# Tail of the down projection: the gain multiply of c22 moved from Pool to Vector, with the waits of the final output stage reworked

A Trainium2 kernel in raw Bass, reviewed for correctness before it was run.

## The reference

~~~python
import math
import jax, jax.numpy as jnp
from jax import lax
import numpy as np
D_MODEL = 1024
BATCH = 1
SEQ = 512
DEPTH = 1
HEAD_DIM = 64
ATTN_WIDTH = D_MODEL // 2
ATTN_HEADS = ATTN_WIDTH // HEAD_DIM
MOBA_BLOCK = 256
MOBA_TOPK = 3
Q_CHUNK = 64
POOL_WIDTH = D_MODEL // 4
POOL_WINDOWS = (2, 4, 8, 16)
POOL_GROUPS = len(POOL_WINDOWS)
POOL_GROUP_DIM = POOL_WIDTH // POOL_GROUPS
CONV_WIDTH = D_MODEL // 4
CONV_KERNEL = 31
N_BRANCHES = 3
D_FF = -(-8 * D_MODEL // (3 * 256)) * 256
REL_BUCKETS = 32
REL_MAX_DIST = 128
EPS = 1e-6
NEG = -1e30
IN_WIDTH = 3 * ATTN_WIDTH + POOL_WIDTH + 2 * CONV_WIDTH + N_BRANCHES * D_MODEL
IN_SPLITS = [ATTN_WIDTH, 2 * ATTN_WIDTH, 3 * ATTN_WIDTH,
             3 * ATTN_WIDTH + POOL_WIDTH,
             3 * ATTN_WIDTH + POOL_WIDTH + 2 * CONV_WIDTH]
kernel_name = "hybrid_gated_moba_pool_conv_block"
def rms_norm(x, g):
    xf = x.astype(jnp.float32)
    y = xf * lax.rsqrt(jnp.mean(xf * xf, axis=-1, keepdims=True) + EPS)
    return (y * g.astype(jnp.float32)).astype(x.dtype)
def t5_bucket(rel):
    n = jnp.maximum(rel, 0)
    max_exact = REL_BUCKETS // 2
    nf = jnp.maximum(n, 1).astype(jnp.float32)
    large = max_exact + (jnp.log(nf / max_exact) / math.log(REL_MAX_DIST / max_exact)
                         * (REL_BUCKETS - max_exact)).astype(jnp.int32)
    large = jnp.minimum(large, REL_BUCKETS - 1)
    return jnp.where(n < max_exact, n, large)
def moba_attention(q, k, v, rel_bias):
    B, H, S, dh = q.shape
    n_blocks = -(-S // MOBA_BLOCK)
    s_pad = n_blocks * MOBA_BLOCK
    pad = ((0, 0), (0, 0), (0, s_pad - S), (0, 0))
    q, k, v = jnp.pad(q, pad), jnp.pad(k, pad), jnp.pad(v, pad)
    k_blocks = k.reshape(B, H, n_blocks, MOBA_BLOCK, dh)
    v_blocks = v.reshape(B, H, n_blocks, MOBA_BLOCK, dh)
    k_mean = jnp.mean(k_blocks.astype(jnp.float32), axis=3)
    n_sel = min(MOBA_TOPK, n_blocks)
    scale = HEAD_DIM ** -0.5
    table_t = rel_bias.T.astype(jnp.float32)
    b_ix = jnp.arange(B)[:, None, None, None]
    h_ix = jnp.arange(H)[None, :, None, None]
    offs = jnp.arange(MOBA_BLOCK)
    blk_ids = jnp.arange(n_blocks)
    def chunk(start):
        blk = start // MOBA_BLOCK
        qf = lax.dynamic_slice_in_dim(q, start, Q_CHUNK, axis=2).astype(jnp.float32)
        q_pos = start + jnp.arange(Q_CHUNK)
        gate = jnp.einsum('bhqd,bhnd->bhqn', qf, k_mean)
        gate = jnp.where(blk_ids < blk, gate, -jnp.inf)
        _, idx = lax.top_k(gate, n_sel)
        sel_ok = idx < blk
        k_sel = k_blocks[b_ix, h_ix, idx].astype(jnp.float32)
        v_sel = v_blocks[b_ix, h_ix, idx].astype(jnp.float32)
        k_pos_sel = idx[..., None] * MOBA_BLOCK + offs
        bias_sel = table_t[h_ix[..., None], t5_bucket(q_pos[:, None, None] - k_pos_sel)]
        logit_sel = jnp.einsum('bhqd,bhqjkd->bhqjk', qf, k_sel) * scale + bias_sel
        logit_sel = jnp.where(sel_ok[..., None], logit_sel, NEG)
        own_start = blk * MOBA_BLOCK
        k_own = lax.dynamic_slice_in_dim(k, own_start, MOBA_BLOCK, axis=2).astype(jnp.float32)
        v_own = lax.dynamic_slice_in_dim(v, own_start, MOBA_BLOCK, axis=2).astype(jnp.float32)
        rel_own = q_pos[:, None] - (own_start + offs)[None, :]
        bias_own = table_t[:, t5_bucket(rel_own)]
        logit_own = jnp.einsum('bhqd,bhkd->bhqk', qf, k_own) * scale + bias_own
        logit_own = jnp.where(rel_own >= 0, logit_own, NEG)
        logits = jnp.concatenate(
            [logit_sel.reshape(B, H, Q_CHUNK, n_sel * MOBA_BLOCK), logit_own], axis=-1)
        probs = jax.nn.softmax(logits, axis=-1)
        p_sel = probs[..., :n_sel * MOBA_BLOCK].reshape(B, H, Q_CHUNK, n_sel, MOBA_BLOCK)
        p_own = probs[..., n_sel * MOBA_BLOCK:]
        out = (jnp.einsum('bhqjk,bhqjkd->bhqd', p_sel, v_sel)
               + jnp.einsum('bhqk,bhkd->bhqd', p_own, v_own))
        return out.astype(q.dtype)
    starts = jnp.arange(0, s_pad, Q_CHUNK, dtype=jnp.int32)
    outs = lax.map(chunk, starts)
    out = outs.transpose(1, 2, 0, 3, 4).reshape(B, H, s_pad, dh)
    return out[:, :, :S]
def pool_mixer(u, w_group, scale):
    B, S, C = u.shape
    uf = u.astype(jnp.float32)
    cs = jnp.cumsum(uf, axis=1)
    t = jnp.arange(1, S + 1, dtype=jnp.float32)[:, None]
    parts = []
    for g, w in enumerate(POOL_WINDOWS):
        sl = slice(g * POOL_GROUP_DIM, (g + 1) * POOL_GROUP_DIM)
        c = cs[..., sl]
        lag = jnp.pad(c, ((0, 0), (w, 0), (0, 0)))[:, :S]
        parts.append((c - lag) / jnp.minimum(t, float(w)) - uf[..., sl])
    d = jnp.stack(parts, axis=2)
    y = jnp.einsum('bsgc,gcd->bsgd', d, w_group.astype(jnp.float32)).reshape(B, S, C)
    return (y * scale.astype(jnp.float32)).astype(u.dtype)
def conv_module(u_glu, w_dw, b_dw, ln_g, ln_b):
    a, gt = jnp.split(u_glu, 2, axis=-1)
    u = a * jax.nn.sigmoid(gt)
    y = lax.conv_general_dilated(
        u, w_dw[:, None, :].astype(u.dtype), window_strides=(1,),
        padding=[(CONV_KERNEL - 1, 0)], dimension_numbers=('NWC', 'WIO', 'NWC'),
        feature_group_count=CONV_WIDTH) + b_dw
    yf = y.astype(jnp.float32)
    mu = jnp.mean(yf, axis=-1, keepdims=True)
    var = jnp.mean(jnp.square(yf - mu), axis=-1, keepdims=True)
    yn = (yf - mu) * lax.rsqrt(var + EPS) * ln_g + ln_b
    return jax.nn.silu(yn).astype(u.dtype)
def setup_inputs(seed: int = 0) -> dict:
    key = jax.random.key(seed)
    ks = jax.random.split(key, 20)
    def nrm(k, shape, s):
        return jax.random.normal(k, shape, jnp.float32) * s
    gd = POOL_GROUP_DIM
    return {
        "x": nrm(ks[0], (BATCH, SEQ, D_MODEL), 1.0),
        "pre_mix_g": 1.0 + nrm(ks[1], (DEPTH, D_MODEL), 0.1),
        "w_in": nrm(ks[2], (DEPTH, D_MODEL, IN_WIDTH), D_MODEL ** -0.5),
        "b_gate": nrm(ks[3], (DEPTH, N_BRANCHES * D_MODEL), 0.1),
        "w_attn_o": nrm(ks[4], (DEPTH, ATTN_WIDTH, D_MODEL), ATTN_WIDTH ** -0.5),
        "rel_bias": nrm(ks[5], (REL_BUCKETS, ATTN_HEADS), 0.5),
        "w_pool_g": nrm(ks[6], (DEPTH, POOL_GROUPS, gd, gd), gd ** -0.5),
        "pool_scale": 1.0 + nrm(ks[7], (DEPTH, POOL_WIDTH), 0.1),
        "w_pool_o": nrm(ks[8], (DEPTH, POOL_WIDTH, D_MODEL), POOL_WIDTH ** -0.5),
        "w_dw": nrm(ks[9], (DEPTH, CONV_KERNEL, CONV_WIDTH), CONV_KERNEL ** -0.5),
        "b_dw": nrm(ks[10], (DEPTH, CONV_WIDTH), 0.02),
        "conv_ln_g": 1.0 + nrm(ks[11], (DEPTH, CONV_WIDTH), 0.1),
        "conv_ln_b": nrm(ks[12], (DEPTH, CONV_WIDTH), 0.02),
        "w_conv_o": nrm(ks[13], (DEPTH, CONV_WIDTH, D_MODEL), CONV_WIDTH ** -0.5),
        "w_out": nrm(ks[14], (DEPTH, D_MODEL, D_MODEL), D_MODEL ** -0.5),
        "post_mix_g": 1.0 + nrm(ks[15], (DEPTH, D_MODEL), 0.1),
        "pre_ffn_g": 1.0 + nrm(ks[16], (DEPTH, D_MODEL), 0.1),
        "w_ffn_in": nrm(ks[17], (DEPTH, D_MODEL, 2 * D_FF), D_MODEL ** -0.5),
        "w_ffn_out": nrm(ks[18], (DEPTH, D_FF, D_MODEL), D_FF ** -0.5),
        "post_ffn_g": 1.0 + nrm(ks[19], (DEPTH, D_MODEL), 0.1),
    }
def reference(x, pre_mix_g, w_in, b_gate, w_attn_o, rel_bias, w_pool_g, pool_scale,
              w_pool_o, w_dw, b_dw, conv_ln_g, conv_ln_b, w_conv_o, w_out, post_mix_g,
              pre_ffn_g, w_ffn_in, w_ffn_out, post_ffn_g):
    B, S, D = x.shape
    for l in range(DEPTH):
        h = rms_norm(x, pre_mix_g[l])
        proj = h @ w_in[l]
        q, k, v, u_pool, u_conv, g_logits = jnp.split(proj, IN_SPLITS, axis=-1)
        def heads(t):
            return t.reshape(B, S, ATTN_HEADS, HEAD_DIM).transpose(0, 2, 1, 3)
        attn = moba_attention(heads(q), heads(k), heads(v), rel_bias)
        attn = attn.transpose(0, 2, 1, 3).reshape(B, S, ATTN_WIDTH) @ w_attn_o[l]
        pool = pool_mixer(u_pool, w_pool_g[l], pool_scale[l]) @ w_pool_o[l]
        conv = conv_module(u_conv, w_dw[l], b_dw[l], conv_ln_g[l], conv_ln_b[l]) @ w_conv_o[l]
        gates = jax.nn.sigmoid(g_logits + b_gate[l]).reshape(B, S, N_BRANCHES, D)
        merged = gates[:, :, 0] * attn + gates[:, :, 1] * pool + gates[:, :, 2] * conv
        x = x + rms_norm(merged @ w_out[l], post_mix_g[l])
        h = rms_norm(x, pre_ffn_g[l])
        gt, up = jnp.split(h @ w_ffn_in[l], 2, axis=-1)
        f = (jax.nn.silu(gt) * up) @ w_ffn_out[l]
        x = x + rms_norm(f, post_ffn_g[l])
    return x
_drawn_inputs = setup_inputs
def setup_inputs(seed=0):
    import zlib
    import numpy as np
    out = dict(_drawn_inputs(seed))
    spreads = {}
    factors = {'b_dw': 2.787, 'conv_ln_b': 6.365}
    for name, (base, spread) in spreads.items():
        noise = np.random.default_rng([zlib.crc32(name.encode()), seed]).standard_normal(out[name].shape)
        drawn = base * np.exp(spread * noise) if base else spread * noise
        out[name] = __import__('jax').numpy.asarray(drawn.astype(out[name].dtype))
    for name, factor in factors.items():
        out[name] = (out[name] * factor).astype(out[name].dtype)
    return out
~~~

## The kernel before

This version passed the check below.

Parts that the change does not touch are left out, as marked.

~~~python
import math
from contextlib import ExitStack
import numpy as np
import concourse.bass as bass
from concourse import mybir
F32 = mybir.dt.float32
F32R = mybir.dt.float32r
BF16 = mybir.dt.bfloat16
ALU = mybir.AluOpType
ACT = mybir.ActivationFunctionType
P = 128
SEQ = 512
D_MODEL = 1024
DFF = 2816
TOK = SEQ // P
KT = D_MODEL // P
PAIRS = 4
HEAD = 64
ATT = 512
GATES = 3 * KT
COL_Q, COL_K, COL_V, COL_POOL = 0, ATT, 2 * ATT, 3 * ATT
COL_CONV = COL_POOL + 256
COL_GATE = COL_CONV + 512
CONV_K = 31
CONV_PAD = 32
POOL_PAD = 16
EPS = 1e-6
BIAS_LEN = 640
MASKED = -1e30
FIRST_UNITS = 6
PAIR_UNITS = 9
U_MIX = FIRST_UNITS + PAIRS * PAIR_UNITS
U_OUT = U_MIX + KT
U_FF = U_OUT + 8
FF_TILES = DFF // P
FF_PLAIN = 2
U_DOWN = U_FF + 2 * FF_PLAIN
FF_PAIRS = FF_TILES - FF_PLAIN
FF_HALF = FF_TILES // 2
RING = 3
TOK_HALF = SEQ // 2
K_HALF = KT // 2
GROUPS = 4
PRODUCTS = 7
PR_P1, PR_P5, PR_P6, PR_P3, PR_P7, PR_P2, PR_P4 = range(1, PRODUCTS + 1)
PAIR_BANKS = [(6, 2, 7), (3, 4, 5)]
DOWN_STEPS = 7 * FF_HALF
DOWN_UNITS = (DOWN_STEPS + 1) // 2
PH_P1, PH_P2, PH_P4, PH_P6, PH_P7, PH_P5, PH_P3 = range(7)
DOWN_BANKS = [(0, 1), (2, 3), (6, 7), (0, 1), (4, 5), (0, 1), (0, 1)]
DOWN_FIRST = (PH_P1, PH_P2, PH_P4, PH_P7)
PIECES = (FF_HALF + 1) // 2
SUM_S3, SUM_S2, SUM_S1, SUM_S4 = range(4)
COMB_CHUNKS = (FF_HALF + 1) // 2
COMB_STEPS = 8 * COMB_CHUNKS
def down_steps(n):
    return [divmod(q, FF_HALF) for q in range(2 * n, min(2 * n + 2, DOWN_STEPS))]
def down_loads(n):
    steps = down_steps(n)
    if len(steps) == 2 and steps[0][0] == steps[1][0]:
        return [(steps[0][0], steps[0][1], 0, 2)]
    return [(ph, k, i, 1) for i, (ph, k) in enumerate(steps)]
def down_raw_count(n):
    return 16 * ((U_DOWN + n % RING) // RING) + 16 * sum(len(down_loads(m)) for m in range(n % RING, n + 1, RING))
def down_split_count(n):
    return sum(len(down_loads(m)) for m in range(n + 1))
C11_MADE, C21_PART, C21_MADE, C22_MADE = 26, 28, 30, 35
def sum_count(which, k, count):
    return which * PIECES + (k + count - 1) // 2 + 1
# ... lines 70 to 73 left out
V_PRE, V_GATE, V_PSCALE, V_BDW, V_LNG, V_LNB, V_DW = 0, 8, 32, 34, 36, 38, 40
V_LEN = 40 + 2 * CONV_K
C_RATIO, C_INV = 0, 32
C_LEN = 34
HEAD_ROWS = (slice(0, HEAD), slice(HEAD, P))
def in_ring(u):
    return u if u < U_OUT else u - 8
def build(nc, x, w_in, w_branch, w_out, w_ffn_in, w_ffn_out, vecs, post_mix_g, pre_ffn_g, post_ffn_g,
          rel_bias, w_pool_g, pool_const, out):
    comb = nc.dram_tensor("comb", (4, FF_HALF * P, SEQ), F32, kind="Internal").ap()
    bias_scratch = nc.dram_tensor("bias_scratch", (2 * PAIRS, BIAS_LEN), F32, kind="Internal").ap()
# ... lines 85 to 123 left out
    x1 = at("x1", 180, [TOK, D_MODEL])
    gain = at("gain", 196, [D_MODEL])
    junk = at("junk", 200, [D_MODEL], BF16)
    xn = at("xn", 100, [2, D_MODEL])
# ... lines 128 to 144 left out
    s_lo = at("s_lo", 154, [RING, 2, TOK_HALF], F32R)
    c11 = at("c11", 36, [2, SEQ])
    c22 = at("c22", 40, [2, SEQ])
    c12 = at("c12", 44, [2, SEQ])
    c21 = at("c21", 48, [2, SEQ])
    s3 = at("s3", 52, [FF_HALF, TOK_HALF])
    s2 = at("s2", 63, [FF_HALF, TOK_HALF])
# ... lines 152 to 163 left out
    row_sum = at("row_sum", 207.28125, [8])
    row_inv = at("row_inv", 207.3125, [8])
    stat = at("stat", 207.34375, [96])
    spare = at("spare", 207.75, [8])
    with ExitStack() as ctx:
        bank = [ctx.enter_context(nc.psum_tensor(f"bank{i}", [P, SEQ], F32)) for i in range(8)]
        def sem(name):
            return ctx.enter_context(nc.semaphore(name))
        raw_full = [sem(f"raw_full{i}") for i in range(RING)]
        x_full = [sem(f"x_full{i}") for i in range(TOK)]
        x1_full = [sem("x1_full0"), sem("x1_full1")]
        gain_full, vec_full, tab_full, pool_w_full = (
            sem("gain_full"), sem("vec_full"), sem("tab_full"), sem("pool_w_full"))
        bias_stored, bias_full, out_stored = sem("bias_stored"), sem("bias_full"), sem("out_stored")
        hi_done, lo_done, unit_done = sem("hi_done"), sem("lo_done"), sem("unit_done")
        ident_done, prep_done, pads_done, pool_w_split = (
            sem("ident_done"), sem("prep_done"), sem("pads_done"), sem("pool_w_split"))
        bias_filled, bias_spread = sem("bias_filled"), sem("bias_spread")
        sq_done, pool_tick, rstd_done, xn_done, xt_done = (
            sem("sq_done"), sem("pool_tick"), sem("rstd_done"), sem("xn_done"), sem("xt_done"))
        h_hi_done, h_lo_done = sem("h_hi_done"), sem("h_lo_done")
        const_full, low_rest_done, eps_put = sem("const_full"), sem("low_rest_done"), sem("eps_put")
        acc_act, acc_dve, qk_hi, k_zeroed = sem("acc_act"), sem("acc_dve"), sem("qk_hi"), sem("k_zeroed")
        s_full, s_read, exp_done, inv_done, p_ready = (
            sem("s_full"), sem("s_read"), sem("exp_done"), sem("inv_done"), sem("p_ready"))
        t_full, t_hi, t_read = sem("t_full"), sem("t_hi"), sem("t_read")
        vo_full, vo_hi, vo_read = sem("vo_full"), sem("vo_hi"), sem("vo_read")
        o_moved, o_summed = sem("o_moved"), sem("o_summed")
        conv_step, ln_act, ln_dve, ln_mm, ln_rstd, d_done, br_split, br_mm, br_act, br_ready = (
            sem("conv_step"), sem("ln_act"), sem("ln_dve"), sem("ln_mm"), sem("ln_rstd"), sem("d_done"),
            sem("br_split"), sem("br_mm"), sem("br_act"), sem("br_ready"))
        sums_done, sums_scaled = sem("sums_done"), sem("sums_scaled")
        mix_read, mix_part, mix_sum, m_hi, m_lo = sem("mix_read"), sem("mix_part"), sem("mix_sum"), sem("m_hi"), sem("m_lo")
        d0_full, d1_full, yg_done, x1_done, h2_hi, h2_lo, xt2_done = (
            sem("d0_full"), sem("d1_full"), sem("yg_done"), sem("x1_done"), sem("h2_hi"), sem("h2_lo"),
            sem("xt2_done"))
        silu_done, u_read = sem("silu_done"), sem("u_read")
        x_rebuilt, x12_moved, t_made, t_hi_done, t_lo_done = sem("x_rebuilt"), sem("x12_moved"), sem("t_made"), sem("t_hi_done"), sem("t_lo_done")
        pair_full = [sem("pair_full0"), sem("pair_full1")]
        w_summed, last_summed, blk_hi_done, blk_lo_done, prod_done = (
            sem("w_summed"), sem("last_summed"), sem("blk_hi_done"), sem("blk_lo_done"), sem("prod_done"))
        part_moved, u22_done, g_sum_done = sem("part_moved"), sem("u22_done"), sem("g_sum_done")
        u4_full, y1_full, c_gained, y_gained, out_ready = (
            sem("u4_full"), sem("y1_full"), sem("c_gained"), sem("y_gained"), sem("out_ready"))
        comb_step = [sem("comb_step0"), sem("comb_step1")]
        f_summed, s_hi_done, s_lo_done, p_moved, c_made = (
            sem("f_summed"), sem("s_hi_done"), sem("s_lo_done"), sem("p_moved"), sem("c_made"))
        block = ctx.enter_context(nc.Block())
        x_tiles = x[0].rearrange("(t p) d -> p t d", p=P)
        w_dn_k = w_ffn_out[0].rearrange("(k p) n -> p k n", p=P)
        comb_k = [comb[i].rearrange("(k p) n -> p k n", p=P) for i in range(4)]
        def whole(tile):
            return tile
        def k2(tile):
            return tile.rearrange("p (k c) -> p k c", k=2)
        def pair_unit_freed(p, j):
            if j < 2:
                return acc_dve, 2 + 2 * p + j + 1
            return acc_act, 4 + 7 * p + (j - 2) + 1
        FIRST_FREED = [(acc_act, 1), (acc_dve, 1), (acc_act, 2), (acc_dve, 2), (acc_act, 3), (acc_act, 4)]
        @block.sync
        def _(sp):
            def load(u, slot, src, view):
                if not (isinstance(u, int) and u < RING):
                    sp.wait_ge(lo_done, u - RING + 1)
                sp.dma_start(view(raw[:, slot, :]), src).then_inc(raw_full[slot], 16)
            for t in range(TOK):
                sp.dma_start(x_tok[:, t, 0:D_MODEL], x[0, t * P:(t + 1) * P, :]).then_inc(x_full[t], 16)
            first = [COL_CONV + 256, COL_CONV, COL_CONV + 384, COL_CONV + 128, COL_POOL, COL_POOL + 128]
            for u, col in enumerate(first):
                if u in (RING, RING + 1):
                    sp.wait_ge(low_rest_done, u - RING + 1)
                load(u, u % RING, w_in[col // P], whole)
                if u == RING + 1:
                    sp.wait_ge(bias_spread, 32)
                    sp.dma_start(bias_scratch, bias_vec[0:8, :]).then_inc(bias_stored, 16)
                if u == 0:
                    sp.dma_start(vec[:, :], vecs).then_inc(vec_full, 16)
                if u == 2:
                    sp.dma_start(table[0:8, :], rel_bias).then_inc(tab_full, 16)
                    sp.dma_start(const[:, :], pool_const).then_inc(const_full, 16)
                    sp.wait_ge(prep_done, 1)
                    for g in range(4):
                        r0, c = (g % 2) * 64, g // 2
                        sp.dma_start(pool_w[r0:r0 + 64, c, r0:r0 + 64], w_pool_g[0, g]).then_inc(pool_w_full, 16)
            def pair_loads(p):
                for j in range(PAIR_UNITS):
                    tile = [COL_Q, COL_K, COL_V][j] // P + p if j < 3 else COL_GATE // P + 6 * p + (j - 3)
                    load(FIRST_UNITS + PAIR_UNITS * p + j, j % RING,
# ... lines 253 to 265 left out
            for n in range(8):
                u = U_OUT + n
                half, kp = n // 4, n % 4
                load(u, u % RING, w_out[half, kp], whole)
                if n == 7:
                    sp.wait_ge(m_lo, KT)
                    sp.dma_start(gain[:, :], bass.AP(post_mix_g.tensor, 0, [[0, P], [1, D_MODEL]])).then_inc(gain_full, 16)
                    sp.dma_start(gain_ffn[:, :], bass.AP(pre_ffn_g.tensor, 0, [[0, P], [1, D_MODEL]])).then_inc(gain_full, 16)
                    sp.dma_start(x1[:, 2:4, :], x_tiles[:, 2:4, :]).then_inc(x1_full[1], 16)
            def ff_load(e, slot):
# ... lines 276 to 304 left out
            for n in range(DOWN_UNITS):
# ... lines 306 to 311 left out
                if n == 3:
                    sp.dma_start(gain[:, :], bass.AP(post_ffn_g.tensor, 0, [[0, P], [1, D_MODEL]])).then_inc(gain_full, 16)
                if n == 5:
                    for chain in range(2):
                        sp.wait_ge(comb_step[chain], 16 * COMB_STEPS // 2)
                for ph, k, i, count in down_loads(n):
                    sp.dma_start(k2(raw[:, u % RING, :])[:, i:i + count, :], down_src(ph, k, count))\
                      .then_inc(raw_full[u % RING], 16)
            for m, t in enumerate((2, 3, 0, 1)):
                for half in range(2):
                    sp.wait_ge(out_ready, 2 * m + half + 1)
                    sp.dma_start(out[0, t * P:(t + 1) * P, half * SEQ:(half + 1) * SEQ],
                                 x1[:, t, half * SEQ:(half + 1) * SEQ]).then_inc(out_stored, 16)
            sp.wait_ge(out_stored, 16 * 2 * TOK)
        @block.gpsimd
        def _(pool):
# ... lines 328 to 345 left out
            for t in range(TOK):
                pool.wait_ge(sq_done, t + 1)
                pool.tensor_tensor(stat[:, 8 + t:9 + t], stat[:, t:t + 1], stat[:, 95:96], ALU.pow).then_inc(rstd_done, 1)
            for u in range(2):
# ... lines 350 to 394 left out
                    comb_dma(1, comb[0, rows_of(chain), :], rows_of(chain), chain)
                for chain in range(2):
                    comb_dma(1, w_ffn_out[0, low_of(chain), SEQ:], rows_of(chain), chain, add=True)
                for chain in range(2):
                    comb_dma(2, w_ffn_out[0, low_of(chain), SEQ:], rows_of(chain), chain)
                for chain in range(2):
                    comb_dma(2, w_ffn_out[0, rows_of(chain), SEQ:], rows_of(chain), chain, add=True)
                for chain in range(2):
                    comb_dma(3, comb[1, rows_of(chain), :], rows_of(chain), chain)
                for chain in range(2):
                    comb_dma(3, w_ffn_out[0, low_of(chain), 0:SEQ], rows_of(chain), chain, add=True)
            for c in range(0, COMB_CHUNKS, 2):
                combine(c)
            pool.wait_ge(ln_dve, 5)
            pool.tensor_tensor(stat[:, 68:72], stat[:, 64:68], stat[:, 88:92], ALU.pow).then_inc(ln_rstd, 1)
            for m in range(KT - 1):
                b = m % 2
                pool.wait_ge(mix_read, m + 1)
                link(pool.tensor_tensor(mix[:, b, 0, :], mix[:, b, 0, :], mix[:, b, 1, :], ALU.add))
                pool.tensor_tensor(mix[:, b, 0, :], mix[:, b, 0, :], mix[:, b, 2, :], ALU.add).then_inc(mix_sum, 1)
            for t in range(TOK):
                pool.wait_ge(sq_done, TOK + 3 * t + 2)
                link(pool.tensor_tensor(stat[:, 24 + t:25 + t], stat[:, 12 + t:13 + t], stat[:, 16 + t:17 + t], ALU.add))
                rsqrt(24 + t, 28 + t, 32 + t, 1.0 / D_MODEL, 4 * EPS).then_inc(rstd_done, 1)
                pool.wait_ge(sq_done, TOK + 3 * t + 3)
                rsqrt(20 + t, 36 + t, 40 + t, 1.0 / D_MODEL, EPS).then_inc(rstd_done, 1)
            def weight_sums(n, q, loads):
                m11, m12 = raw_pair[:, 0, q, 0:SEQ], raw_pair[:, 0, q, SEQ:]
                m21, m22 = raw_pair[:, 1, q, 0:SEQ], raw_pair[:, 1, q, SEQ:]
                pool.wait_ge(pair_full[q], loads)
                if not isinstance(n, int) or n >= 1:
                    pool.wait_ge(blk_lo_done, n * GROUPS - 2)
                pool.tensor_tensor(w_sum[:, 0, :], m21, m22, ALU.add).then_inc(w_summed, 1)
                pool.wait_ge(w_summed, n * 3 + 1)
                if not isinstance(n, int) or n >= 1:
                    pool.wait_ge(last_summed, n)
                pool.tensor_tensor(w_sum[:, 1, :], w_sum[:, 0, :], m11, ALU.subtract).then_inc(w_summed, 1)
                pool.tensor_tensor(m21, m11, m21, ALU.subtract).then_inc(w_summed, 1)
            for n in range(2):
                weight_sums(n, n, 32)
            with pool.Fori(1, FF_PAIRS // 2) as i:
                for q in range(2):
                    weight_sums(i * 2 + q, q, i * 32 + 32)
            pool.wait_ge(gain_full, 48)
            for i, (c, half) in enumerate(((c11, 0), (c21, 0), (c22, 1))):
                for t in range(2):
                    pool.wait_ge(sq_done, 16 + 2 * i + t + 1)
                    pool.tensor_tensor(c[:, t, :], c[:, t, :], gain[:, half * SEQ:(half + 1) * SEQ], ALU.mult)\
                        .then_inc(c_gained, 1)
            def final_rstd(t):
                link(pool.tensor_scalar(stat[:, 56 + t:57 + t], stat[:, 48 + t:49 + t], 1.0 / D_MODEL,
                                        stat[:, 52 + t:53 + t], ALU.mult, ALU.add))
                pool.tensor_tensor(stat[:, 60 + t:61 + t], stat[:, 56 + t:57 + t], stat[:, 95:96], ALU.pow)\
                    .then_inc(rstd_done, 1)
            pool.wait_ge(sq_done, 16 + 6)
            link(pool.tensor_scalar(stat[:, 52:56], stat[:, 44:48], 1.0 / D_MODEL, EPS, ALU.mult, ALU.add))
            final_rstd(0)
            final_rstd(1)
            for t in (2, 3):
                pool.wait_ge(sq_done, 16 + 5 + t)
                final_rstd(t)
        @block.scalar
        def _(act):
            def hi(u, slot):
                act.wait_ge(raw_full[slot], _raw_count(u, slot))
                if not (isinstance(u, int) and u < RING):
                    act.wait_ge(unit_done, in_ring(u) - RING + 1 if isinstance(u, int) else u)
                act.activation(w_hi[:, ring_slot(u, slot), :], raw[:, slot, :], ACT.Copy).then_inc(hi_done, 1)
            def ring_slot(u, slot):
                return in_ring(u) % RING
            def hi_at(u, slot, hslot, loads, done):
                act.wait_ge(raw_full[slot], loads)
                act.wait_ge(unit_done, done)
                act.activation(w_hi[:, hslot, :], raw[:, slot, :], ACT.Copy).then_inc(hi_done, 1)
            nsq = 0
            def square_sum(in_, col, scrap):
                nonlocal nsq
                if nsq:
                    act.wait_ge(sq_done, nsq)
                nsq += 1
                act.activation(scrap, in_, ACT.Square, accum_out=stat[:, col:col + 1]).then_inc(sq_done, 1)
            for t in range(TOK):
                act.wait_ge(x_full[t], 16)
                if t == 0:
                    act.wait_ge(eps_put, 1)
                square_sum(x_tok[:, t, 0:D_MODEL + 1], t, junk_x[:, 0:D_MODEL + 1])
            hi(0, 0)
            act.wait_ge(vec_full, 16)
            for k in range(KT):
                act.wait_ge(xt_done, TOK + k)
                act.activation(h_hi[:, k, :], bank[k][:, :], ACT.Copy, scale=vec[:, V_PRE + k:V_PRE + k + 1])\
                   .then_inc(h_hi_done, 1)
# ... lines 487 to 512 left out
            def v_hi_part(p):
                act.wait_ge(vo_full, 3 * p + 1)
                for head, cols in enumerate(HEAD_ROWS):
                    ins = act.activation(v_parts[:, head, :, cols],
                                         bank[7][:, :].rearrange("p (k c) -> p k c", c=P)[:, :, cols], ACT.Copy)
# ... lines 518 to 525 left out
            def pair_steps(p, last):
                for j in range(PAIR_UNITS):
# ... lines 528 to 559 left out
                    if j == 0:
                        for head, rows in enumerate(HEAD_ROWS):
                            ins = act.activation(q_parts[rows, head, :], bank[j % RING][rows, :], ACT.Copy)
                        ins.then_inc(qk_hi, 1)
                    elif j == 1:
                        for head, rows in enumerate(HEAD_ROWS):
                            for to in HEAD_ROWS:
                                ins = act.activation(k_hi2[to, head, :], bank[j % RING][rows, :], ACT.Copy)
# ... lines 568 to 608 left out
            def wo_hi_part(n):
                u = U_OUT + n
                half, kp = divmod(n, 4)
                act.wait_ge(raw_full[u % RING], 16 * (u // RING + 1))
                act.activation(wo_hi[half][:, 2 * kp:2 * kp + 2, :], k2(raw[:, u % RING, :]), ACT.Copy).then_inc(hi_done, 1)
            def hi_int(u):
                hi_at(u, u % RING, in_ring(u) % RING, 16 * (u // RING + 1), in_ring(u) - RING + 1)
# ... lines 616 to 640 left out
            def h2_hi_part(t):
                act.wait_ge(xt2_done, t + 1)
                for q, b in enumerate((D0[t], D1[t])):
                    act.activation(h_hi[:, 4 * q:4 * q + 4, t * P:(t + 1) * P],
                                   bank[b][:, :].rearrange("p (k c) -> p k c", c=P), ACT.Copy).then_inc(h2_hi, 1)
# ... lines 646 to 664 left out
            def x12_part():
                for m, t in enumerate((2, 3)):
                    act.wait_ge(h2_lo, 2 * t + 1)
                    act.activation(t_sum[:, 2, :, m * P:(m + 1) * P],
# ... lines 669 to 772 left out
            for n in range(2, DOWN_UNITS):
# ... lines 774 to 777 left out
                if n == down_done(PH_P1) + 2:
                    act.wait_ge(prod_done, PRODUCTS * FF_PAIRS)
                    for t in range(2):
                        act.activation(c11[:, t, :], bank[DOWN_BANKS[PH_P1][t]][:, :], ACT.Copy).then_inc(p_moved, 1)
                if n == down_done(PH_P6) + 2:
                    for t in range(2):
                        act.activation(c21[:, t, :], bank[DOWN_BANKS[PH_P6][t]][:, :], ACT.Copy, scale=-1.0)\
                           .then_inc(p_moved, 1)
                if n == C11_MADE + 1:
                    for t in range(2):
                        act.wait_ge(c_made, 1 + t)
                        square_sum(c11[:, t, :], 46 + t, junk[:, 0:SEQ])
                if n == C21_MADE + 1:
                    for t in range(2):
                        act.wait_ge(c_made, 5 + t)
                        square_sum(c21[:, t, :], 48 + t, junk[:, 0:SEQ])
                if n == down_done(PH_P5) + 1:
                    for t in range(2):
                        if t == 0:
                            act.wait_ge(u4_full, 1)
                        else:
                            act.wait_ge(unit_done, in_ring(U_DOWN) + down_done(PH_P5))
                        act.activation(c22[:, t, :], bank[DOWN_BANKS[PH_P5][t]][:, :], ACT.Copy).then_inc(p_moved, 1)
                if n == C22_MADE + 1:
                    for t in range(2):
                        act.wait_ge(c_made, 7 + t)
                        square_sum(c22[:, t, :], 44 + t, junk[:, 0:SEQ])
            for t in range(2):
                act.wait_ge(y1_full, t + 1)
                square_sum(bank[DOWN_BANKS[PH_P3][t]][:, :], 50 + t, junk[:, 0:SEQ])
        @block.vector
        def _(dve):
# ... lines 810 to 816 left out
            def wo_lo_part(n):
                u = U_OUT + n
                half, kp = divmod(n, 4)
                ks = slice(2 * kp, 2 * kp + 2)
                lo(wo_lo[half][:, ks, :], u % RING, (k2(raw[:, u % RING, :]), wo_hi[half][:, ks, :].bitcast(F32)), u + 1)
            dve.memset(x_tok[:, :, D_MODEL:D_MODEL + 1], math.sqrt(D_MODEL * EPS)).then_inc(eps_put, 1)
            dve.memset(pool_w[:, :, :], 0.0).then_inc(prep_done, 1)
# ... lines 824 to 895 left out
            def v_lo_part(p):
                dve.wait_ge(vo_hi, 3 * p + 1)
                for head, cols in enumerate(HEAD_ROWS):
                    ins = dve.tensor_tensor(v_parts[:, head, :, HEAD_ROWS[1 - head]],
                                            bank[7][:, :].rearrange("p (k c) -> p k c", c=P)[:, :, cols],
# ... lines 901 to 925 left out
            def pair_steps(p, last, first=False):
                for j in range(PAIR_UNITS):
# ... lines 928 to 968 left out
                    if j < 2:
                        dve.wait_ge(qk_hi, 2 * p + j + 1)
                        for head, rows in enumerate(HEAD_ROWS):
                            if j == 0:
                                dst, part = q_parts[HEAD_ROWS[1 - head], head, :], q_parts[rows, head, :]
# ... lines 974 to 1062 left out
            def residual(t):
                if t == 0:
                    dve.wait_ge(gain_full, 32)
                else:
                    dve.wait_ge(x1_done, t)
                if t % 2 == 0:
                    dve.wait_ge(x1_full[t // 2], 16)
                dve.wait_ge(sq_done, TOK + 3 * t + 1)
                dve.tensor_tensor(y_gain[:, 0:SEQ], bank[D0[t]][:, :], gain[:, 0:SEQ], ALU.mult).then_inc(yg_done, 1)
                dve.wait_ge(sq_done, TOK + 3 * t + 2)
                dve.tensor_tensor(y_gain[:, SEQ:], bank[D1[t]][:, :], gain[:, SEQ:], ALU.mult).then_inc(yg_done, 1)
                dve.wait_ge(yg_done, 2 * t + 2)
                dve.wait_ge(rstd_done, TOK + 2 * t + 1)
# ... lines 1076 to 1083 left out
            def h2_lo_part(t):
                for q, b in enumerate((D0[t], D1[t])):
                    dve.wait_ge(h2_hi, 2 * t + q + 1)
                    dve.tensor_tensor(h_lo[:, 4 * q:4 * q + 4, t * P:(t + 1) * P],
# ... lines 1088 to 1208 left out
            def s_lo_part(n):
                done = down_split_count(n - 1)
                for m, (ph, k, i, count) in enumerate(down_loads(n)):
                    ks = slice(k, k + count)
                    dve.wait_ge(s_hi_done, done + m + 1)
# ... lines 1214 to 1237 left out
                if which == SUM_S3:
                    dve.tensor_tensor(s3[:, ks, :], f11[:, ks, :], f21[:, ks, :], ALU.add).then_inc(f_summed, 1)
                elif which == SUM_S2:
                    dve.wait_ge(f_summed, SUM_S3 * PIECES + piece + 1)
                    dve.tensor_tensor(s2[:, ks, :], f22[:, ks, :], s3[:, ks, :], ALU.subtract).then_inc(f_summed, 1)
                elif which == SUM_S1:
                    dve.tensor_tensor(s1[:, ks, :], f21[:, ks, :], f22[:, ks, :], ALU.subtract).then_inc(f_summed, 1)
                else:
                    dve.wait_ge(f_summed, SUM_S2 * PIECES + piece + 1)
                    dve.tensor_tensor(s4[:, ks, :], s2[:, ks, :], f12[:, ks, :], ALU.add).then_inc(f_summed, 1)
            def add_product(c, ph):
                for t in range(2):
                    dve.tensor_tensor(c[:, t, :], bank[DOWN_BANKS[ph][t]][:, :], c[:, t, :], ALU.add).then_inc(c_made, 1)
            def take_product(c, ph):
                for t in range(2):
                    dve.tensor_tensor(c[:, t, :], c[:, t, :], bank[DOWN_BANKS[ph][t]][:, :], ALU.subtract)\
                       .then_inc(c_made, 1)
            def add_x1(c, i, t, half):
                cols, r = slice(half * SEQ, (half + 1) * SEQ), 60 + (t + 2) % TOK
                dve.scalar_tensor_tensor(out=x1[:, t, cols], in0=c[:, i, :], scalar=stat[:, r:r + 1],
                                         in1=x1[:, t, cols], op0=ALU.mult, op1=ALU.add).then_inc(out_ready, 1)
            for n in range(2, DOWN_UNITS):
                if n == 2:
                    dve.wait_ge(prod_done, PRODUCTS * FF_PAIRS)
                    dve.wait_ge(u_read, FF_TILES)
                down_lo(n)
                s_lo_part(n)
                if n - 2 < 4 * PIECES:
                    token_sum(n - 2)
                if n == C11_MADE:
                    dve.wait_ge(p_moved, 2)
                    dve.wait_ge(unit_done, in_ring(U_DOWN) + down_done(PH_P2))
                    add_product(c11, PH_P2)
                if n == C21_PART:
                    dve.wait_ge(p_moved, 4)
                    dve.wait_ge(unit_done, in_ring(U_DOWN) + down_done(PH_P4))
                    add_product(c21, PH_P4)
                if n == C21_MADE:
                    dve.wait_ge(c_made, 4)
                    dve.wait_ge(unit_done, in_ring(U_DOWN) + down_done(PH_P7))
                    take_product(c21, PH_P7)
                if n == C22_MADE:
                    dve.wait_ge(p_moved, 6)
                    add_product(c22, PH_P7)
            for t in range(2):
                dve.wait_ge(rstd_done, 12 + t + 1)
                dve.wait_ge(c_gained, 6)
                add_x1(c21, t, 2 + t, 0)
                add_x1(c22, t, 2 + t, 1)
            for t in range(2):
                dve.wait_ge(sq_done, 22 + t + 1)
                dve.scalar_tensor_tensor(out=c12[:, t, :], in0=bank[DOWN_BANKS[PH_P3][t]][:, :], scalar=-1.0,
                                         in1=gain[:, SEQ:], op0=ALU.mult, op1=ALU.mult).then_inc(y_gained, 1)
                dve.wait_ge(rstd_done, 14 + t + 1)
                add_x1(c11, t, t, 0)
                dve.wait_ge(y_gained, t + 1)
                add_x1(c12, t, t, 1)
        @block.tensor
        def _(pe):
            def mm3(dst, a_hi, a_lo, b_hi, b_lo, start, stop, resumed=False):
                pe.matmul(dst, a_hi, b_hi, start=start, stop=False, skip_group_check=resumed)
                pe.matmul(dst, a_hi, b_lo, start=False, stop=False, skip_group_check=resumed)
                return pe.matmul(dst, a_lo, b_hi, start=False, stop=stop, skip_group_check=resumed)
            def unit(slot, dst, m_hi_, m_lo_, before_k=None, cols=slice(0, SEQ)):
                for k in range(KT):
                    if before_k:
                        before_k(k)
                    ins = mm3(dst[:, cols], w_hi[:, slot, k * P:(k + 1) * P], w_lo[:, slot, k * P:(k + 1) * P],
                              m_hi_[:, k, cols], m_lo_[:, k, cols], k == 0, k == KT - 1)
                return ins
            pe.wait_ge(ident_done, 1)
            def turn_tile(t, k):
                return pe.transpose(bank[k][:, t * P:(t + 1) * P], x_tok[:, t, k * P:(k + 1) * P], ident[:, :])
            for t in range(TOK):
                if t != 1:
                    for _ in range(5 if t else 20):
                        pe.transpose(bank[5][:, SEQ - P:SEQ], ident[:, :], ident[:, :])
                pe.wait_ge(xn_done, t + 1)
                for k in range(KT):
                    ins = turn_tile(t, k)
                    if t == TOK - 1:
                        if k == KT - 1:
                            for _ in range(14):
                                ins = turn_tile(t, k)
                        ins.then_inc(xt_done, 1)
                if t < TOK - 1:
                    ins.then_inc(xt_done, 1)
            def first_k(u):
                def before(k):
                    if u == 0:
                        pe.wait_ge(h_lo_done, k + 1)
                    if k == KT // 2:
                        pe.wait_ge(low_rest_done, u + 1)
                return before
            for u in range(FIRST_UNITS):
# ... lines 1333 to 1368 left out
            def pair_steps(p, last):
                for j in range(PAIR_UNITS):
# ... lines 1371 to 1379 left out
                    if last and j == 0:
                        pe.wait_ge(ln_dve, 1)
                        pe.wait_ge(t_read, 8 * p)
                        for n, part in enumerate((t1, t2)):
                            for c in range(2):
                                ins = pe.matmul(bank[5][:, :], mean_w[:, :], part[:, c, :], start=(n + c == 0),
                                                stop=(n + c == 2))
                        ins.then_inc(ln_mm, 1)
                    if last and j == 2:
                        pe.wait_ge(ln_dve, 3)
                        for n, part in enumerate((t1, t2)):
                            for c in range(2):
                                ins = pe.matmul(bank[6][:, :], mean_w[:, :], part[:, c, :], start=(n + c == 0),
# ... lines 1393 to 1447 left out
            for m in range(KT):
# ... lines 1449 to 1455 left out
                else:
                    pe.wait_ge(mix_read, m - 1)
                for i, ks in enumerate((range(0, 4), range(4, 6), range(6, 8))):
                    if m == 0 and i:
                        pe.wait_ge(br_ready, 1 + i)
# ... lines 1461 to 1464 left out
                ins.then_inc(unit_done, 1)
            def out_tile(half, t, ks):
                dst = bank[(D0, D1)[half][t]]
                for k in ks:
                    if half == 0 and t == 0:
                        pe.wait_ge(m_lo, k + 1)
                    if t == 0 and k % 2 == 0:
                        pe.wait_ge(lo_done, U_OUT + 4 * half + k // 2 + 1)
                    ts = slice(t * P, (t + 1) * P)
                    ins = mm3(dst[:, :], h_hi[:, k, ts], h_lo[:, k, ts], wo_hi[half][:, k, :], wo_lo[half][:, k, :],
                              k == 0, k == KT - 1)
                return ins
# ... lines 1477 to 1496 left out
            def ff_slot(e):
                return in_ring(U_FF + e) % RING
            for n, (cols, ready) in enumerate(((slice(0, 256), 4), (slice(256, 512), 8))):
                pe.wait_ge(h2_lo, ready)
                for e in range(3):
# ... lines 1502 to 1566 left out
            for n in range(DOWN_UNITS - RING):
                pe.wait_ge(lo_done, U_DOWN + n + 1)
                pe.wait_ge(s_lo_done, down_split_count(n))
                steps = list(enumerate(down_steps(n)))
                if n in (turned, turned + 1):
                    for t in range(2):
# ... lines 1573 to 1590 left out
            for t in range(2):
                for n in range(DOWN_UNITS - RING, DOWN_UNITS):
                    if t == 0:
                        pe.wait_ge(lo_done, U_DOWN + n + 1)
                        pe.wait_ge(s_lo_done, down_split_count(n))
                    for i, (ph, k) in enumerate(down_steps(n)):
                        ins = down(n, i, ph, k, t)
                ins.then_inc(y1_full, 1)
def _raw_count(u, slot):
    return 16 * (u // RING + 1)
MIX_BANK = [3, 0]
D0, D1 = [6, 7, 0, 1], [2, 3, 4, 5]
FFB = [6, 2, 7, 3]
# ... lines 1604 to 1606 left out
def pooling_constants():
    c = np.zeros((P, C_LEN), np.float32)
    for tile in range(2):
        for half in range(2):
            w = (2, 4, 8, 16)[2 * tile + half]
            rows = slice(64 * half, 64 * half + 64)
            c[rows, 16 * tile:16 * tile + 16] = w / np.minimum(np.arange(1, 17), w)
            c[rows, C_INV + tile] = 1.0 / w
    return c
def kernel(**inputs):
# ... lines 1617 to 1637 left out
    for name, value in feeds:
        value = _np.ascontiguousarray(value)
        arrays[f"in_{name}_dram"] = value
        args.append(nc.dram_tensor(f"in_{name}_dram", value.shape, _mybir.dt.from_np(value.dtype),
                                   kind="ExternalInput").ap())
    args.append(nc.dram_tensor("out_0_dram", (1, SEQ, D_MODEL), F32, kind="ExternalOutput").ap())
# ... lines 1644 to 1647 left out
~~~

## The change

The change shortens the end of the kernel. Pool now applies the post-FFN gain only to c11 and c21. The Vector engine multiplies c22 itself inside its down-projection loop, one token tile at each of `n = 36` and `n = 37`, tracked by a new semaphore `c22_gained`. For the last quadrant, Vector starts `-y * gain` from PSUM as soon as the PE signals `y1_full`, so that this product runs alongside ScalarE's sum of squares.

~~~diff
--- before.py
+++ after.py
@@ -204,8 +204,9 @@
             sem("w_summed"), sem("last_summed"), sem("blk_hi_done"), sem("blk_lo_done"), sem("prod_done"))
         part_moved, u22_done, g_sum_done = sem("part_moved"), sem("u22_done"), sem("g_sum_done")
         u4_full, y1_full, c_gained, y_gained, out_ready = (
             sem("u4_full"), sem("y1_full"), sem("c_gained"), sem("y_gained"), sem("out_ready"))
+        c22_gained = sem("c22_gained")
         comb_step = [sem("comb_step0"), sem("comb_step1")]
         f_summed, s_hi_done, s_lo_done, p_moved, c_made = (
             sem("f_summed"), sem("s_hi_done"), sem("s_lo_done"), sem("p_moved"), sem("c_made"))
         block = ctx.enter_context(nc.Block())
@@ -435,12 +436,12 @@
             with pool.Fori(1, FF_PAIRS // 2) as i:
                 for q in range(2):
                     weight_sums(i * 2 + q, q, i * 32 + 32)
             pool.wait_ge(gain_full, 48)
-            for i, (c, half) in enumerate(((c11, 0), (c21, 0), (c22, 1))):
+            for i, c in enumerate((c11, c21)):
                 for t in range(2):
                     pool.wait_ge(sq_done, 16 + 2 * i + t + 1)
-                    pool.tensor_tensor(c[:, t, :], c[:, t, :], gain[:, half * SEQ:(half + 1) * SEQ], ALU.mult)\
+                    pool.tensor_tensor(c[:, t, :], c[:, t, :], gain[:, 0:SEQ], ALU.mult)\
                         .then_inc(c_gained, 1)
             def final_rstd(t):
                 link(pool.tensor_scalar(stat[:, 56 + t:57 + t], stat[:, 48 + t:49 + t], 1.0 / D_MODEL,
                                         stat[:, 52 + t:53 + t], ALU.mult, ALU.add))
@@ -1278,15 +1279,21 @@
                     take_product(c21, PH_P7)
                 if n == C22_MADE:
                     dve.wait_ge(p_moved, 6)
                     add_product(c22, PH_P7)
+                if n in (C22_MADE + 1, C22_MADE + 2):
+                    t = n - C22_MADE - 1
+                    dve.wait_ge(sq_done, 16 + 4 + t + 1)
+                    dve.wait_ge(gain_full, 48)
+                    dve.tensor_tensor(c22[:, t, :], c22[:, t, :], gain[:, SEQ:], ALU.mult).then_inc(c22_gained, 1)
             for t in range(2):
                 dve.wait_ge(rstd_done, 12 + t + 1)
-                dve.wait_ge(c_gained, 6)
+                dve.wait_ge(c_gained, 4)
                 add_x1(c21, t, 2 + t, 0)
+                dve.wait_ge(c22_gained, t + 1)
                 add_x1(c22, t, 2 + t, 1)
             for t in range(2):
-                dve.wait_ge(sq_done, 22 + t + 1)
+                dve.wait_ge(y1_full, t + 1)
                 dve.scalar_tensor_tensor(out=c12[:, t, :], in0=bank[DOWN_BANKS[PH_P3][t]][:, :], scalar=-1.0,
                                          in1=gain[:, SEQ:], op0=ALU.mult, op1=ALU.mult).then_inc(y_gained, 1)
                 dve.wait_ge(rstd_done, 14 + t + 1)
                 add_x1(c11, t, t, 0)
~~~

## The check

The check is the build for the chip, then a run in the instruction-level simulator with its race detector on. The run must end, and the outputs must be finite and agree with the reference within bounds. The ways it can end:

A. it passes
B. a data race: two accesses to the same memory (SBUF, PSUM or DRAM) that nothing orders, a PSUM bank conflict among them
C. a semaphore race: a wait that different increments can meet, or an increment or clear that is not ordered with a wait and can change what the wait sees
D. deadlock or hang: instructions wait on each other for ever, whether the build finds the cycle, the simulator stops, or the run times out
E. NaN or inf turns up in an output or on the way
F. wrong values: finite, but they differ from the reference by more than the check allows
G. a read of memory that was never written or still holds another tile's data, or an access out of bounds
H. the build refuses the kernel: no space, an operand or instruction that the hardware rules do not allow, or a check of the builder such as low-precision accumulation
I. the chip stops the program with an error

## The review, before the run

**PSUM banks 0 and 1 at the tail (least trusted).** `DOWN_BANKS[PH_P3]` is `(0, 1)`. After `act.wait_ge(y1_full, t + 1)`, ScalarE runs `square_sum(bank[DOWN_BANKS[PH_P3][t]][:, :], 50 + t, ...)`. That reads all 128 partitions and 512 columns of bank `t`.

The old Vector code waited for `sq_done` 23 + t, which is the increment of that same square, so Vector's read came after ScalarE's. The new line is `dve.wait_ge(y1_full, t + 1)`, followed by `in0=bank[DOWN_BANKS[PH_P3][t]][:, :]`. Both engines now leave the same PE increment and read the same bank in every quadrant. No semaphore orders the two reads. The later `rstd_done` 15 + t depends on the square, but Vector waits for it only after its PSUM read.

The bytes do not conflict, since both accesses are reads. The Trainium skill's PSUM page nevertheless counts ScalarE-read against VectorE-read on one bank and quadrant as a collision that returns wrong data.

The overlap is likely in time. PE finishes tile 0 only after units 36 to 38, which are five steps of three matmuls. Meanwhile Vector has four `add_x1` calls to do and then stands at `y1_full` beside ScalarE. For t = 1 the two paths are also close in length.

The rest of the kernel avoids this pattern. `residual` waits for `sq_done, TOK + 3 * t + 1` and `+ 2` before it reads D0 and D1, although the PE signal alone would satisfy the data dependence. The other visible ScalarE/Vector pairs either read different banks or have Vector wait for ScalarE's result. The open question is whether the detector counts read against read.

**c22 in place.**
- `add_product(c22, PH_P7)` at n = 35 raises `c_made` to 7 and 8.
- ScalarE waits for 7 + t, squares, and raises `sq_done` to 21 + t. The count is 4 + 12 = 16, then c11 gives 17 and 18, c21 gives 19 and 20, and c22 gives 21 and 22.
- Vector waits for `16 + 4 + t + 1` = 21 + t, so the multiply follows both the write of c22 and ScalarE's read of it.
- `add_x1(c22, ...)` waits for `c22_gained` t + 1, which closes the same-engine read after write.

**Loop bounds.** `DOWN_STEPS` is 77 and `DOWN_UNITS` is 39, so n reaches 38. Both 36 and 37 occur.

**Deadlock.** At n = 36 Vector has already run `down_lo` and `s_lo_part`. It then waits for a square that ScalarE performs in its own n = 36 trip. That trip needs `c_made` 7 and 8, both raised at n = 35, and the release of older ring units. The low parts of those units are already made. No cycle appears.

**c_gained.** Pool now makes four increments, in the order c11, c11, c21, c21. `dve.wait_ge(c_gained, 4)` covers c21 and the later c11 reads. No shown wait asks for 6 any more.

**gain.** Three loads of 16 make 48. Vector waits for 48 before it reads the post-FFN gain, and that is the full count.

**rstd_done and out_ready.** Pool still waits for `sq_done` 22, then 23 and 24. The counts 13 to 16 match Vector's waits. The order of `add_x1` calls still matches SP's `(2, 3, 0, 1)` stores.

**c12.** It is written after `y1_full` and read after `y_gained`. PE completion is sufficient for the data in the bank.

**Numerics, shapes and hardware rules.** It is the same multiply with the same `gain[:, SEQ:]` half. The operands are fp32 `[128, 512]` in SBUF, starting at partition 0. One more semaphore stays below the limit.

Everything except the tail read closes. That read lost its only ordering against the other engine on the same bank.

Chances: A 0.29, B 0.64, C 0.01, D 0.02, E 0.005, F 0.02, G 0.005, H 0.005, I 0.005.

Forecast: B.

## The result

The version failed with a data race.

~~~text
PsumBankConflict: PSUM bank conflict (core 0): Activation READ(bank0) and the earlier DVE READ(bank0) both use PSUM bank 0, partitions 0-31, and nothing orders them: the earlier instruction is DVE instruction #775 and engine Activation is only synchronized with DVE instructions through #770. Two engines may not access one 2048-byte PSUM bank within the same 32-partition quadrant at the same time, reads included and whether or not their bytes overlap (here partitions 0-127 on DVE and 0-127 on Activation): the bank is one single-ported RAM per partition and the hardware does not arbitrate. On trn2 the NEFF runs to completion and NRT reports TRAINIUM_NC_ERROR_TYPE_PSUM_COLLISION (NRT_EXEC_COMPLETED_WITH_ERR, code 1004), a colliding read can return corrupted data and a colliding Activation or DVE write is mostly dropped; measured for every pairing of a PE write, an Activation read or write and a DVE read or write in one block, clean across quadrants and across banks. Order the two with a semaphore wait, or put them on different banks. (neuron-cc's scheduler fences such pairs, in a pass concourse does not run; Tile serializes the accesses to each PSUM bank.)
Prior Instruction I-3249 : DVE TensorScalarPtr wait:S[y1_full]>=1 out=[dt.float32@c12_111_set:[[1024, 128], [1, 512]]] in=[dt.float32@bank0_set:[[512, 128], [1, 512]], -1, dt.float32@gain_88_set+512:[[1024, 128], [1, 512]]] op0=AluOpType.mult reverse0=False op1=AluOpType.mult reverse1=False apply_transpose=False is_tensor_scalar_addr=False is_scalar_tensor_tensor=True is_tensor_tensor_scan=False negate_second_output=False  update:S[y_gained]++1
Current Instruction I-1748 : ACT Activation wait:S[sq_done]>=22 out=[dt.bfloat16@junk_89_set:[[1024, 128], [1, 512]], dt.float32@stat_129_set+50:[[96, 128], [1, 1]]] in=[dt.float32@bank0_set:[[512, 128], [1, 512]], 0, 1, 0] func=ActivationFunctionType.Square  update:S[sq_done]++1
~~~

## The repair

A later version passed the same check. Against the failing version:

~~~diff
--- before.py
+++ after.py
@@ -1286,19 +1286,19 @@
                     dve.wait_ge(gain_full, 48)
                     dve.tensor_tensor(c22[:, t, :], c22[:, t, :], gain[:, SEQ:], ALU.mult).then_inc(c22_gained, 1)
             for t in range(2):
                 dve.wait_ge(rstd_done, 12 + t + 1)
                 dve.wait_ge(c_gained, 4)
                 add_x1(c21, t, 2 + t, 0)
                 dve.wait_ge(c22_gained, t + 1)
                 add_x1(c22, t, 2 + t, 1)
             for t in range(2):
-                dve.wait_ge(y1_full, t + 1)
+                dve.wait_ge(sq_done, 22 + t + 1)
                 dve.scalar_tensor_tensor(out=c12[:, t, :], in0=bank[DOWN_BANKS[PH_P3][t]][:, :], scalar=-1.0,
                                          in1=gain[:, SEQ:], op0=ALU.mult, op1=ALU.mult).then_inc(y_gained, 1)
                 dve.wait_ge(rstd_done, 14 + t + 1)
                 add_x1(c11, t, t, 0)
                 dve.wait_ge(y_gained, t + 1)
                 add_x1(c12, t, t, 1)
         @block.tensor
         def _(pe):
             def mm3(dst, a_hi, a_lo, b_hi, b_lo, start, stop, resumed=False):
~~~

## Why

**The fault.** The changed tail of the Vector block reads PSUM under a weaker wait than before. The failing version has `dve.wait_ge(y1_full, t + 1)`, then `dve.scalar_tensor_tensor(out=c12[:, t, :], in0=bank[DOWN_BANKS[PH_P3][t]][:, :], ...)`. ScalarE's tail has `act.wait_ge(y1_full, t + 1)`, then `square_sum(bank[DOWN_BANKS[PH_P3][t]][:, :], 50 + t, junk[:, 0:SEQ])`. `DOWN_BANKS[PH_P3]` is `(0, 1)`, so both engines read the same bank for each t, over partitions 0-127.

PE's increment of `y1_full` orders each reader after the last matmul. It does not order the readers against each other.

**The message, counted out.** The DVE instruction carries `wait:S[y1_full]>=1`, reads `bank0_set` and writes `c12_111_set`, which is the trip t = 0. The Activation reads `bank0_set` and accumulates into `stat_129_set+50`, which is column 50 + 0, also t = 0.

Its printed wait, `S[sq_done]>=22`, is the chain inside `square_sum`. There are 4 squares on `x_tok`, 12 in the residual stage, as the waits up to `TOK + 3 * t + 3` imply, and 2 each for c11, c21 and c22, which makes 22 before this one. That wait orders ScalarE only after its own earlier squares. The square under discussion makes the 23rd increment.

The checker states that Activation "is only synchronized with DVE instructions through #770", while the reading instruction is #775. The four one-instruction `add_x1` calls on c21 and c22 stand directly before it. They would fill #771 to #774 if waits take no number. On that reading #770 is the end of Vector's loop, which PE's waits on `lo_done` and `s_lo_done` carry to ScalarE through `y1_full`. This numbering fits, but the left-out lines do not let it be proved.

No other line closes the gap. `dve.wait_ge(rstd_done, 14 + t + 1)` does depend on the square, since `final_rstd(t)` for t = 2 and 3 waits for `sq_done` 23 and 24. It stands after the Vector read, however. For t = 1 Vector has already seen `rstd_done` 15, which covers only the square of t = 0. Bank 1 is therefore open in the same way, although the report names only bank 0.

**The repair.** It changes one line, back to `dve.wait_ge(sq_done, 22 + t + 1)`. `sq_done` 23 and 24 are the increments of the two tail squares themselves, so Vector's read begins only after ScalarE's read of that bank has completed. PE's write is still covered, because the square waits for `y1_full`. This is a true ordering of the two accesses and not a way round the check.

**What has nothing to do with it.** All other parts of the change remain in the passing version:
- the multiply of c22 on Vector with `c22_gained`;
- Pool's loop reduced to c11 and c21;
- `dve.wait_ge(c_gained, 4)`.

The pass with these lines in place clears them for this check.

**What is not settled.** The report shows a missing order, not how far the two reads overlapped in time. Ordering them the other way round was not run. Nothing shown gives the time that the wait on `sq_done` costs.

## On a chip

It would also do harm on a chip whenever the two reads overlap: the Trainium skill's PSUM page records ScalarE-read with VectorE-read on one bank and quadrant raising PSUM_COLLISION (status 1004) in 20 of 20 executes, with colliding readers mostly getting wrong data. Here that could corrupt both the sum of squares and the product in c12. Whether this kernel's two reads would overlap on silicon was not run.

## The review in hindsight

The review was right in both letter and place. The deciding step was "Both engines now leave the same PE increment and read the same bank in every quadrant. No semaphore orders the two reads." It also noticed that the wait on `rstd_done` comes only after the PSUM read, which closed the one route by which the order could have been inherited.

Comparison with `residual`, where Vector waits for `sq_done` before reading D0 and D1, was good supporting evidence. It suggested that the old wait had served as a bank guard, since the data dependence needed only PE's signal.

The passage on timing ("The overlap is likely in time") was not needed. The tool's complaint is that nothing orders the two accesses, whatever their lengths. The clearance of c22, `c_gained`, `gain` and the counts is borne out by the repaired version, which keeps those lines and passes.

## What to carry to other kernels

When a wait is replaced by an earlier one to gain overlap, list everything the old wait ordered, including accesses that share no written byte. In PSUM, two reads by ScalarE and VectorE of one bank and quadrant need an order just as a write and a read do. A common producer semaphore orders each reader after the write but not the readers against each other. A wait placed after the access, even one that depends on the other engine, does not protect it.
